# A change to a kernel

A Trainium2 kernel in raw Bass. Each change is traced through the code before it is run; then its result is given, and at the end why.

## The inputs

From the reference program:

~~~python
D_MODEL = 1024
BATCH = 1
SEQ = 512
DEPTH = 1
DEC_BATCH = 8
DEC_SEQ = 1
PAST_LEN = 512
PAGE_SIZE = 128
HEAD_DIM = 64
HEADS_PER_GROUP = 4
DIL_GROUPS = ((128, 1), (512, 4), (2048, 16))
N_ATT_GROUPS = len(DIL_GROUPS)
ATT_WIDTH = N_ATT_GROUPS * HEADS_PER_GROUP * HEAD_DIM
ATT_OUT = HEADS_PER_GROUP * HEAD_DIM
QBLOCK = 128
POOL_WINDOWS = (2, 4, 8, 16)
N_POOL_GROUPS = len(POOL_WINDOWS)
POOL_WIDTH = D_MODEL // 2
POOL_GROUP = POOL_WIDTH // N_POOL_GROUPS
POOL_BUF = max(POOL_WINDOWS) - 1
SSM_WIDTH = D_MODEL // 2
SSM_GROUP_CH = 16
SSM_GROUPS = SSM_WIDTH // SSM_GROUP_CH
SSM_STATE = 64
N_BRANCH = 3
IN_COLS = 3 * ATT_WIDTH + POOL_WIDTH + SSM_WIDTH + N_BRANCH * D_MODEL
SPLIT_POINTS = (ATT_WIDTH, 2 * ATT_WIDTH, 3 * ATT_WIDTH,
                3 * ATT_WIDTH + POOL_WIDTH, 3 * ATT_WIDTH + POOL_WIDTH + SSM_WIDTH)
D_FF = ((8 * D_MODEL + 3 * 256 - 1) // (3 * 256)) * 256
ALPHA = (2 * DEPTH) ** 0.25
BETA = (8 * DEPTH) ** -0.25
LN_EPS = 1e-5
~~~

The reference program's inputs, by name, type and shape:

~~~text
x_prompt: float32 [1, 512, 1024]
x_sample: float32 [8, 1, 1024]
cache_k_w128: float32 [1, 8, 128, 4, 64]
cache_v_w128: float32 [1, 8, 128, 4, 64]
cache_k_w512: float32 [1, 8, 512, 4, 64]
cache_v_w512: float32 [1, 8, 512, 4, 64]
cache_k_w2048: float32 [1, 8, 512, 4, 64]
cache_v_w2048: float32 [1, 8, 512, 4, 64]
state_pool: float32 [1, 8, 15, 512]
state_ssm_re: float32 [1, 8, 32, 64]
state_ssm_im: float32 [1, 8, 32, 64]
w_in: float32 [1, 1024, 6400]
pool_w: float32 [1, 4, 128, 128]
pool_scale: float32 [1, 512]
ssm_lambda_re: float32 [1, 32, 64]
ssm_lambda_im: float32 [1, 32, 64]
ssm_b_re: float32 [1, 32, 64, 16]
ssm_b_im: float32 [1, 32, 64, 16]
ssm_c_re: float32 [1, 32, 16, 64]
ssm_c_im: float32 [1, 32, 16, 64]
ssm_d: float32 [1, 512]
ssm_log_step: float32 [1, 32]
ssm_w_glu: float32 [1, 512, 512]
w_br_att: float32 [1, 256, 1024]
w_br_pool: float32 [1, 512, 1024]
w_br_ssm: float32 [1, 512, 1024]
w_out: float32 [1, 1024, 1024]
ln1_g: float32 [1, 1024]
ln1_b: float32 [1, 1024]
ffn_w_gate: float32 [1, 1024, 2816]
ffn_w_up: float32 [1, 1024, 2816]
ffn_w_down: float32 [1, 2816, 1024]
ln2_g: float32 [1, 1024]
ln2_b: float32 [1, 1024]
~~~

## The kernel

This version passes the check below. Parts that the changes do not touch are left out, as marked.

~~~python
import math
from contextlib import ExitStack
import numpy as np
import concourse.bass as bass
from concourse import mybir
F32 = mybir.dt.float32
F32R = mybir.dt.float32r
I32 = mybir.dt.int32
ALU = mybir.AluOpType
ACT = mybir.ActivationFunctionType
AX = mybir.AxisListType
P = 128
D = 1024
SEQ, DEC = 512, 8
T = SEQ + DEC
HALF = T // 2
KD = D // P
# ... lines 18 to 28 left out
NT = SEQ // P
CH = 8
NC = SEQ // CH
# ... lines 32 to 53 left out
    return 8
def qkv_panel(p):
    n = p - PAN_QKV
# ... lines 57 to 66 stand in the diff
ATT_STEPS = [(h, i) for h in range(HEADS) for i in reversed(range(NT))]
def keys_of(g, i):
    return [kt for kt in range(NT) if kt <= i and (g or kt >= i - 1)]
# ... lines 70 to 72 left out
def inner_steps():
# ... lines 74 to 76 left out
    for hc in range(2):
        if hc:
            where = slots.index((PAN_GLU, 0))
        parts = [[("v_tokens", hc, i)] for i in range(NT)] + [[("k_tokens", hc, i)] for i in range(NT)]
# ... lines 81 to 103 left out
    at = slots.index((PAN_DEC + 2, 0))
# ... lines 105 to 112 left out
def build(nc, ins, outs):
# ... lines 114 to 122 left out
    with ctx:
        ctx.enter_context(nc.allow_non_contiguous_dma(reason="per-feature vectors: one element per partition"))
        place = [((nc.sbuf_base + 31) // 32) * 32]
        def at(name, shape, dt, offset=None):
            size = 4 * int(np.prod(shape[1:]))
            where = place[0] if offset is None else offset
            if offset is None:
                place[0] += (size + 31) // 32 * 32
            return nc.alloc_sbuf_tensor_at(name, shape, dt, offset=where)
# ... lines 132 to 139 left out
        x_hi = at("x_hi", [P, KD, T], F32R, r_xhi)
        x_lo = at("x_lo", [P, KD, T], F32R, r_xlo)
# ... lines 142 to 164 left out
        oldsum = at("oldsum", [P, 4, DEC], F32)
        ein1 = at("ein1", [P, 2, 4, NC], F32)
        dec01 = at("dec01", [P, 4, NC], F32)
        r1, r2, r3 = region(36 * 1024), region(18432), region(16640)
        r_u, r_y, r4 = region(8320), region(8320), region(22784)
        assert place[0] <= nc.sbuf_usable_end, place[0]
        xtok = at("xtok", [P, NT, D], F32, r2)
        xstok = at("xstok", [DEC, D], F32, r3)
        bp = at("bp", [P, 2, 4, CH, 32], F32, r1)
        bt = [at(f"bt{n}", [P, 4, 2, P], F32, r1 + 8192 + 4096 * n) for n in range(2)]
        cp = [at(f"cp{m}", [P, CH + 1, 2, 4, 32], F32, (r1 + 16384, r3)[m]) for m in range(2)]
        kbd = [at(f"kbd{m}", [P, CH, P], F32, (r1 + 25600, r3 + 9216)[m]) for m in range(2)]
        bpc = tg[:, :, :].rearrange("p a b -> p (a b)")[:, 0:CH * P].rearrange("p (k n q c) -> p k n q c", k=CH, n=2, q=4)
        cpc = at("cpc", [P, CH + 1, 2, 4, 16], F32, r_dec)
        t1 = at("t1", [P, 1024], F32, r1 + 29696)
# ... lines 180 to 186 stand in the diff
        dec0 = [at("dec00", [P, 4, NC], F32, r4 + 10752), dec01]
        vsb = at("vsb", [P, 4, 2 * 72], F32, r4 + 11776)
        wrot = at("wrot", [P, 2, 4, NC], F32, r4 + 14080)
        grot = at("grot", [P, 2, 4, NC], F32, r4 + 16128)
        hst = at("hst", [P, 2, 4, 73], F32, r4 + 18176)
        st_out = at("st_out", [36, 2, P], F32, r4 + 20512)
        bbar = at("bbar", [P, 2, 16, 16], F32, r_y)
        cc = at("cc", [P, 2, 16, 16], F32, r_y + 2048)
        h0 = at("h0", [P, 2, DEC, 16], F32, r_y + 4096)
        par = at("par", [P, 34, 16], F32, r_y + 5120)
        braw = at("braw", [P, 2, 16, 16], F32, r1 + 16384)
        craw = at("craw", [P, 2, 4, 2, E], F32, r1 + 18432)
        h0raw = at("h0raw", [P, 2, P], F32, r1 + 22528)
        lrow = at("lrow", [16, 3, P], F32, r1 + 23552)
        srow = at("srow", [16, 2], F32, r1 + 25088)
        u_ssm = at("u_ssm", [P, 4, T], F32, r_u)
        yp_hi = at("yp_hi", [P, 4, T], F32R, r2)
        yp_lo = at("yp_lo", [P, 4, T], F32R, r2 + 8320)
        ys_hi = at("ys_hi", [P, 4, T], F32R, r3)
        ys_lo = at("ys_lo", [P, 4, T], F32R, r3 + 8320)
        q_t = at("q_t", [P, 2, 3, T], F32, r1)
        k_t = at("k_t", [P, 2, 3, T], F32, r1 + 12480)
        v_t = at("v_t", [P, 3, T], F32, r1 + 24960)
        reps = [at("qrep", [32, 3, 256], F32, r1 + 31232), at("krep", [32, 3, 256], F32, r4 + 16384),
# ... lines 211 to 222 left out
        m_hi = at("m_hi", [P, KD, T], F32R, r1)
        m_lo = at("m_lo", [P, KD, T], F32R, r1 + 16640)
# ... lines 225 to 236 left out
        ps = ctx.enter_context(nc.psum_tensor("ps", [P, 8, 512], F32))
# ... lines 238 to 242 left out
        def sem(name):
            if name not in sems:
                sems[name] = ctx.enter_context(nc.semaphore(name))
            return sems[name]
# ... lines 247 to 250 left out
        x_in, par_in, vec_in = sem("x_in"), sem("par_in"), sem("vec_in")
# ... lines 252 to 282 left out
        def _(sp):
            def load(p, slot, src, blocks, wait, rows_of=None):
                if wait is not None:
                    sp.wait_ge(lo_done, wait)
                dst = raw[:, slot, 0:blocks * P].rearrange("p (k n) -> p k n", k=rows_of or blocks)
                sp.dma_start(dst, src).then_inc(raw_full[slot], 16)
            sent = {}
            def store(dst, src, name):
                sent[name] = sent.get(name, 0) + 16
                sp.dma_start(dst, src).then_inc(sem(name), 16)
# ... lines 293 to 299 left out
            for n, (b, c, h) in enumerate(((b_re, c_re, ssm_re), (b_im, c_im, ssm_im))):
# ... lines 301 to 304 left out
            for dst, src in loads:
                sp.dma_start(dst, src).then_inc(par_in, 16)
# ... lines 307 to 311 left out
            for n, vec in enumerate((ln1_g, ln1_b, ln2_g, ln2_b)):
                loads.append((vecs[:, 8 * n:8 * n + 8], vec[0].rearrange("(k p) -> p k", p=P)))
            for dst, src in loads:
# ... lines 315 to 321 stand in the diff
                        sp.dma_start(ust[ct][32 * a:32 * a + 32, q, :, 0:NC],
                                     u_ssm[r, ct, 0:SEQ].rearrange("p (j s c) -> p j s c", j=2, s=4)[:, :, 3 - a, :]
                                     ).then_inc(sem(f"stacked{ct}"), 16)
                    sp.dma_start(ust[ct][0:32, q, 1, NC:], u_ssm[r, ct, SEQ:T]).then_inc(sem(f"stacked{ct}"), 16)
            def cache_load(n):
# ... lines 327 to 329 left out
                sp.dma_start(cbuf[n][0:keys, :, :], src).then_inc(sem(f"cache_in{n}"), 16)
            for p in range(RAW, PAN_OUT):
                load(p, p % RAW, panel_source(p), panel_blocks(p), p - RAW + 1, 2 if p >= PAN_ATTB else None)
                for step in AFTER.get(p - SP_LAG, []) + [x for k in range(8) for x in INNER.get((p - SP_LAG, k), [])]:
                    if step[0] == "ssm_out":
                        ct = step[1]
                        sp.wait_ge(sem("state_staged"), ct + 1)
                        for n, (prompt, sample) in enumerate(((ssmre_p, ssmre_s), (ssmim_p, ssmim_s))):
# ... lines 338 to 341 left out
                    if step == "pool_old":
                        sp.wait_ge(sem("pool_staged"), 1)
                        store(pool_p[0, 0], stage_dec[0:PBUF, :], "pool_sent")
                        store(pool_s[0].rearrange("b s c -> (b s) c"), stage_dec[PBUF:PBUF + DEC, :], "pool_sent")
                    if step[0] in ("v_tokens", "k_tokens"):
                        name, hc, i = step
                        sp.wait_ge(sem(name), NT * hc + i + 1)
                        c = slice(P * hc, P * hc + P)
                        for g in range(N_GROUPS):
                            if g or i == NT - 1:
# ... lines 352 to 354 left out
                                      f"{name}_sent{hc}")
                if p == 10:
# ... lines 357 to 366 stand in the diff
                    for n in range(5):
                        cache_load(n)
                if p == PAN_DEC + 8:
                    sp.wait_ge(sem("reps_done"), 3)
# ... lines 371 to 373 left out
                if p == PAN_DEC + 10:
                    sp.wait_ge(sem("cache_scored"), 1)
                    cache_load(5)
            with sp.Fori(0, KD // 2) as i:
                for j in range(2):
                    load(None, j, v_out[:, :, bass.ds(i * (2 * P) + P * j, P)], 8, i * 2 + (PAN_OUT + j - RAW + 1))
            sp.wait_ge(sem("decode_done"), 1)
            sp.wait_ge(sem("reps_sent"), 16 * 2 * N_GROUPS)
            for n, vec in enumerate((ln2_g, ln2_b)):
                sp.dma_start(gb[:, n, :], vec[0].unsqueeze(0).broadcast_to([P, D])).then_inc(sem("gb_in"), 16)
            with sp.Fori(0, KF) as i:
                for j, view in enumerate((v_gate, v_up)):
                    load(None, j, view[:, :, bass.ds(i * P, P)], 8, i * 2 + (PAN_FF + j - RAW + 1))
            with sp.Fori(0, KD) as i:
                k0 = 0
                for j, blocks in enumerate(DOWN_K):
                    load(None, j % 2, v_down[:, k0:k0 + blocks, bass.ds(i * P, P)], blocks, i * 4 + (PAN_DOWN + j - RAW + 1))
                    k0 += blocks
            for i in range(NT + 1):
                if i in POOL_ADDS:
                    sp.wait_ge(sem("y_added_pool"), POOL_ADDS.index(i) + 1)
                else:
                    sp.wait_ge(sem("y_added"), len([n for n in range(i + 1) if n not in POOL_ADDS]))
# ... lines 397 to 400 left out
            for name, value in sent.items():
                sp.wait_ge(sem(name), value)
        @block.gpsimd
        def _(pool):
# ... lines 405 to 409 left out
            def lo(slot, raw_slot, blocks, n):
                pool.wait_ge(hi_done, n + 1)
                nc.gpsimd.tensor_tensor(w_lo[:, slot, 0:blocks * P], raw[:, raw_slot, 0:blocks * P],
                                        w_hi[:, slot, 0:blocks * P].bitcast(F32), ALU.subtract).then_inc(lo_done, 1)
# ... lines 414 to 465 left out
        def _(pe):
            mm = nc.tensor.matmul
            def tr(out, in_):
                n = in_.partition_size()
                return nc.tensor.transpose(out, in_, ident[0:n, 0:n])
            def multiply(slot, blocks, hi, lo, out_pair, k0=0, first=True, last=True, inner=None,
                         ready=None, middle=None):
                for k in range(blocks):
# ... lines 474 to 476 left out
                    for m, (w, x) in enumerate(((wh, hi), (wh, lo), (wl, hi))):
                        for h in range(2):
                            ins = mm(ps[:, 2 * out_pair + h, 0:HALF], w, x[:, k0 + k, HALF * h:HALF * (h + 1)],
# ... lines 480 to 488 left out
            def panel(p, hi, lo, wait=True):
                pe.wait_ge(lo_done, p + 1)
                if p >= 2:
# ... lines 492 to 509 stand in the diff
                    ins = tr(ps[:, 4, 16 * n:16 * n + 16], lrow[:, n, :])
                ins.then_inc(sem("lam_turned"), 1)
                for n in range(2):
                    for ct in range(4):
                        ins = tr(ps[:, 5 + n, P * ct:P * ct + P], craw[:, n, ct, :, :].rearrange("p g e -> p (g e)"))
                ins.then_inc(sem("c_turned"), 1)
                for n in range(2):
                    ins = tr(ps[:, 7, P * n:P * n + P], h0raw[:, n, :])
                ins.then_inc(sem("h0_turned"), 1)
            def ssm_prep(ct):
                m = ct % 2
                pe.wait_ge(sem("spread"), ct + 1)
                if ct == 0:
                    pe.wait_ge(sem("par_read"), 3)
                    pe.wait_ge(sem("psum_old_read"), 1)
# ... lines 525 to 530 stand in the diff
                        ins = tr(ps[:, 4 + 2 * n + q // 2, P * (k % 4):P * (k % 4) + P],
                                 bp[:, n, q, 4 * half:4 * half + 4, :].rearrange("p k c -> p (k c)"))
                ins.then_inc(sem("bt_turned"), 1)
                pe.wait_ge(sem("bt_copied"), ct + 1)
                for q in range(4):
                    for n in range(2):
                        ins = mm(ps[32 * q:32 * q + 32, 4, 0:256], bp[:, n, q, 0, :], cp[m][:, 0:CH, n, q, :],
# ... lines 538 to 556 stand in the diff
                m = ct % 2
# ... lines 558 to 563 stand in the diff
                for t in range(CH):
                    for n in range(2):
                        for q in range(4):
                            r = slice(32 * q, 32 * q + 32)
                            mm(ps[r, 4, NC * t:NC * t + NC], cp[m][:, t + 1, n, q, :], hst[:, n, q, 0:NC],
                               start=False, stop=n == 1, skip_group_check=True)
                for q in range(4):
                    for n in range(2):
                        ins = mm(ps[32 * q:32 * q + 32, 5, 0:DEC], cp[m][:, 0, n, q, :], hst[:, n, q, 65:73],
                                 start=n == 0, stop=n == 1)
                ins.then_inc(sem("y_formed"), 1)
                for n in range(2):
                    ins = tr(ps[0:36, 6, P * n:P * n + P], hfin[:, n, :])
                ins.then_inc(sem("state_turned"), 1)
            def pool_old():
# ... lines 579 to 583 left out
                for g in range(4):
                    ins = mm(ps[:, 4, DEC * g:DEC * g + DEC], spool[0:120, P * g:P * g + P], wsel[0:120, g, :],
                             start=True, stop=True)
                ins.then_inc(sem("psum_old"), 1)
                for g in range(4):
                    ins = tr(ps[0:PBUF + DEC, 5, P * g:P * g + P], upool[:, g, 16 + SEQ - PBUF:16 + T])
                ins.then_inc(sem("pool_turned"), 1)
            def pool_mix():
                for g in range(4):
                    pe.wait_ge(sem("diff_done"), g + 1)
# ... lines 594 to 599 stand in the diff
                        ins = mm(ps[:, 4 + 2 * (g % 2) + h, 0:HALF], poolw[:, g, :],
                                 upool[:, g, 16 + HALF * h:16 + HALF * (h + 1)], start=True, stop=True)
                    ins.then_inc(sem("pool_mixed"), 1)
            def v_tokens(hc, i):
                pe.wait_ge(drained[(PAN_QKV + 9 * hc + 8) % 2], (PAN_QKV + 9 * hc + 8) // 2 + 1)
                pe.wait_ge(drained[(PAN_QKV + 9 * hc + 7) % 2], (PAN_QKV + 9 * hc + 7) // 2 + 1)
                if hc == 0:
                    pe.wait_ge(sem("y_read"), 4)
                    pe.wait_ge(sem("state_staged"), 4)
                else:
                    pe.wait_ge(sem("o_split"), 8)
                for g in range(N_GROUPS):
                    ins = tr(ps[:, 4 + i, P * g:P * g + P], v_t[:, g, P * i:P * i + P])
                ins.then_inc(sem("v_turned"), 1)
            def k_tokens(hc, i):
                pe.wait_ge(sem("v_tokens"), NT * hc + i + 1)
                for g in range(N_GROUPS):
                    if g or i == NT - 1:
                        ins = tr(ps[:, 4 + i, P * g:P * g + P], k_t[:, hc, g, P * i:P * i + P])
# ... lines 619 to 672 left out
            def scores(n, g):
                h, i = ATT_STEPS[n]
                r = slice(64 * (h % 2), 64 * (h % 2) + 64)
                if n % 8 == 0 and g == 0:
                    pe.wait_ge(sem("k_tokens"), NT * (n // 8 + 1))
# ... lines 678 to 683 left out
            def probs(n, m):
# ... lines 685 to 692 left out
                if m < len(quads):
                    for j, _ in enumerate(quads[m]):
                        c = P * (4 * m + j)
                        ins = tr(ps[:, 7, P * j:P * j + P], sc[:, n % 2, c:c + P])
                    ins.then_inc(sem("pt_turned"), 1)
                if m >= 1:
                    if m == 1 and n >= 1:
                        pe.wait_ge(sem("o_split"), n)
                    for j, (g, kt) in enumerate(quads[m - 1]):
                        ins = mm(ps[r, 6, 0:P], v_tok[:, kt, g, 64 * h:64 * h + 64],
# ... lines 703 to 705 left out
            todo = {"turn_params": turn_params, "ssm_prep": ssm_prep, "ssm_in": ssm_in, "ssm_out": ssm_out,
                    "pool_old": pool_old, "pool_mix": pool_mix, "v_tokens": v_tokens, "k_tokens": k_tokens,
# ... lines 708 to 710 left out
            def run(step):
                name, args = (step[0], step[1:]) if isinstance(step, tuple) else (step, ())
                if name in todo:
# ... lines 714 to 720 stand in the diff
                if p == PAN_GLU:
                    pe.wait_ge(sem("gelu_split_done"), 4)
                if p == PAN_SSMBR + 1:
                    pe.wait_ge(sem("ys_split"), 4)
                rows_of = (x_hi, x_lo)
# ... lines 726 to 733 left out
            for p in range(PAN_ATTB, PAN_OUT):
                pe.wait_ge(lo_done, p + 1)
                for o in range(4):
                    n = OUT_ATTB + 4 * (p - PAN_ATTB) + o
                    pe.wait_ge(drained[n % 2], n // 2)
                    for k in range(2):
                        wh, wl = (w[:, p % RING, 512 * k + P * o:512 * k + P * o + P] for w in (w_hi, w_lo))
                        for m, (w, x) in enumerate(((wh, ya_hi), (wh, ya_lo), (wl, ya_hi))):
                            for h in range(2):
                                ins = mm(ps[:, 2 * (n % 2) + h, 0:HALF], w, x[:, k, HALF * h:HALF * (h + 1)],
# ... lines 744 to 752 left out
            for c in range(KD):
# ... lines 754 to 759 left out
                multiply(p % RING, 8, m_hi, m_lo, n % 2, ready=sem("m_split") if c == 0 else None,
# ... lines 761 to 769 left out
            with pe.Fori(0, KF // 2) as i:
                for j in range(4):
# ... lines 772 to 776 left out
                    multiply((PAN_FF + j) % RING, 8, x_hi, x_lo, j, ready=sem("x1_split") if j == 0 else None
                             ).then_inc(panel_done, 1)
            pe.wait_ge(sem("f_split"), KF)
            def turn(o, read, free):
# ... lines 781 to 784 left out
                tr(ps[0:DEC, 5 + 2 * o, 0:P], tw[:, o, SEQ:T]).then_inc(sem("z_turned"), 1)
            def down_turn(i, first):
                for o in range(2):
                    k0 = 0
                    for j, blocks in enumerate(DOWN_K):
# ... lines 790 to 803 left out
        def _(act):
            A = nc.scalar.activation
            def hi(slot, raw_slot, blocks, n, turn, used=None):
# ... lines 807 to 809 left out
                A(w_hi[:, slot, 0:blocks * P], raw[:, raw_slot, 0:blocks * P], ACT.Copy).then_inc(hi_done, 1)
            def hi_static(p):
# ... lines 812 to 826 stand in the diff
                A(par[:, 6, :], par[:, 4, :], ACT.Sin).then_inc(sem("sin_done"), 1)
                A(par[:, 7, :], par[:, 5, :], ACT.Sin).then_inc(sem("sin_done"), 1)
            def evacuate(p):
# ... lines 830 to 833 left out
                if p < PAN_POOL:
                    u = u_ssm[:, p, 0:SEQ].rearrange("p (s c) -> p c s", s=CH)
                    A(u[:, 0:32, :], ps[:, b, 0:256].rearrange("p (c s) -> p c s", s=CH), ACT.Copy)
                    A(u[:, 32, 0:4], ps[:, b, 256:260], ACT.Copy)
                    A(u[:, 32, 4:8], ps[:, b + 1, 0:4], ACT.Copy)
                    A(u[:, 33:64, :], ps[:, b + 1, 4:252].rearrange("p (c s) -> p c s", s=CH), ACT.Copy)
                    A(u_ssm[:, p, SEQ:T], ps[:, b + 1, 252:260], ACT.Copy).then_inc(drained[p % 2], 1)
                elif p < PAN_POOLG:
                    A(rows(upool[:, p - PAN_POOL, 16:16 + T]), pair(p % 2), ACT.Copy).then_inc(drained[p % 2], 1)
# ... lines 843 to 857 left out
                elif p < PAN_GLU:
# ... lines 859 to 861 left out
                    if kind == 2 and hc == 1 and g == 0:
                        act.wait_ge(sem("v_turned"), NT)
                        act.wait_ge(sem("decode_kept"), 3)
                    dst = (q_t[:, hc, g, :], k_t[:, hc, g, :], v_t[:, g, :])[kind]
                    A(rows(dst), pair(p % 2), ACT.Copy).then_inc(drained[p % 2], 1)
# ... lines 867 to 871 left out
            def ssm_prep(ct):
                act.wait_ge(sem("powers_done"), ct + 1)
                if ct >= 1:
                    act.wait_ge(sem("k_formed"), ct)
                if ct >= 2:
                    act.wait_ge(sem("y_formed"), ct - 1)
                for g in range(2):
                    r = slice(64 * g, 64 * g + 64)
                    A(bp[r].rearrange("p n q k c -> p (n q) k c")[:, :, :, 16 * g:16 * g + 16],
                      bpc[r].rearrange("p k n q c -> p (n q) k c"), ACT.Copy)
                    ins = A(cp[ct % 2][r].rearrange("p k n q c -> p (k n q) c")[:, :, 16 * g:16 * g + 16],
                            cpc[r].rearrange("p k n q c -> p (k n q) c"), ACT.Copy)
                ins.then_inc(sem("spread"), 1)
                act.wait_ge(sem("bt_turned"), ct + 1)
                for n in range(2):
                    for half in range(2):
                        ins = A(bt[n][:, 2 * half:2 * half + 2, :, :].rearrange("p q k c -> p (q k c)"),
                                ps[:, 4 + 2 * n + half, :], ACT.Copy)
                ins.then_inc(sem("bt_copied"), 1)
            def ssm_in(ct):
# ... lines 892 to 898 stand in the diff
                    act.wait_ge(sem(f"state_sent{ct - 1}"), 64)
                A(st_out[:, :, :], ps[0:36, 6, 0:256].rearrange("p (n c) -> p n c", n=2), ACT.Copy).then_inc(sem("state_staged"), 1)
# ... lines 901 to 903 left out
            def high_rows(dst, ct, scale):
                A(dst[:, ct, 0:SEQ].rearrange("p (c s) -> p c s", s=CH),
                  u_ssm[:, ct, 0:SEQ].rearrange("p (s c) -> p c s", s=CH), ACT.Copy, scale=scale)
                return A(dst[:, ct, SEQ:T], u_ssm[:, ct, SEQ:T], ACT.Copy, scale=scale)
# ... lines 908 to 912 left out
            def pool_old():
                act.wait_ge(sem("pool_turned"), 1)
                A(stage_dec[0:PBUF + DEC, :], ps[0:PBUF + DEC, 5, :], ACT.Copy).then_inc(sem("pool_staged"), 1)
            def pool_mix():
                for g in range(4):
                    act.wait_ge(sem("pool_scaled"), g + 1)
                    A(yp_hi[:, g, :], tw[:, g % 2, :], ACT.Copy).then_inc(sem("pool_high"), 1)
            def v_tokens(hc, i):
                act.wait_ge(sem("v_turned"), NT * hc + i + 1)
                A(v_tok[:, i, :, P * hc:P * hc + P], ps[:, 4 + i, 0:384].rearrange("p (g c) -> p g c", g=3),
                  ACT.Copy).then_inc(sem("v_tokens"), 1)
            def k_tokens(hc, i):
                act.wait_ge(sem("k_turned"), NT * hc + i + 1)
# ... lines 926 to 928 left out
                A(k_tok[:, i, g0:3, :], ps[:, 4 + i, P * g0:384].rearrange("p (g c) -> p g c", c=P),
                  ACT.Copy).then_inc(sem("k_tokens"), 1)
            def decode_rep(n):
# ... lines 932 to 934 left out
                A(reps[n][:, 2, :], ps[0:32, b + 1, 0:256], ACT.Copy).then_inc(sem("reps_done"), 1)
            def decode_softmax():
# ... lines 937 to 941 left out
                A(pt32[0:32, 2, :], ps[0:32, 5, 64:96], ACT.Copy).then_inc(sem("p_copied"), 1)
# ... lines 943 to 953 left out
            def probs(n, m):
# ... lines 955 to 957 left out
                if m < len(quads):
# ... lines 959 to 962 left out
                    A(ptr[:, turned % 2, 0:P * k], ps[:, 7, 0:P * k], ACT.Copy).then_inc(sem("pt_copied"), 1)
                else:
                    act.wait_ge(sem("pt_used"), turned)
                    r = slice(64 * (h % 2), 64 * (h % 2) + 64)
                    A(ya_hi[r, h // 2, P * i:P * i + P], ps[r, 6, 0:P], ACT.Copy).then_inc(sem("o_high"), 1)
            t1_row = tw[:, 0, :]
            t2_row = tw[:, 1, :]
            todo = {"ssm_prep": ssm_prep, "ssm_in": ssm_in, "ssm_out": ssm_out, "v_tokens": v_tokens, "k_tokens": k_tokens,
# ... lines 971 to 979 left out
            for p in range(PAN_OUT):
# ... lines 981 to 985 left out
                if p >= PAN_ATTB:
                    for n in range(4 * (p - PAN_ATTB), 4 * (p - PAN_ATTB) + 4):
                        act.wait_ge(sem("m_summed"), n + 1)
                        A(m_hi[:, n, :], z[:, n, :], ACT.Copy, scale=0.5).then_inc(sem("m_high"), 1)
# ... lines 990 to 1018 left out
            for c in range(KD):
# ... lines 1020 to 1022 left out
                A(x_hi[:, c, :], z[:, c, :], ACT.Copy).then_inc(sem("x1_high"), 1)
# ... lines 1024 to 1040 left out
            def to_rows(o, output):
# ... lines 1042 to 1044 left out
                A(zdec[:, c], ps[0:DEC, 5 + 2 * o, 0:P], ACT.Copy).then_inc(drained[2 + o], 1)
# ... lines 1046 to 1064 left out
            for t in range(NT + 1):
                row, n = (ztok[:, t, :], P) if t < NT else (zdec[:, :], DEC)
                A(row, row, ACT.Identity, bias=rn[0:n, 1, t:t + 1], scale=rn[0:n, 0, t:t + 1]).then_inc(sem("y_normed"), 1)
        @block.vector
        def _(dve):
# ... lines 1070 to 1074 left out
                ins.then_inc(sem("dve_seq"), 1)
                dve.wait_ge(sem("dve_seq"), count[0])
            def tell(ins, name):
                told[name] = told.get(name, 0) + 1
                ins.then_inc(sem(name), 1)
                dve.wait_ge(sem(name), told[name])
            def cmul(out_r, out_i, a, s_r, s_i, conj, u, w, part):
                tt = V.tensor_tensor
                tt(u, a, s_r, ALU.mult)
# ... lines 1084 to 1094 stand in the diff
            (TMP, TMP2, TMP3, COS, LBR, LBI, CFR, CFI, L2R, L2I, L4R, L4I, L8R, L8I, PR, PI, A8, TH, KI, NUM, NUM2,
             W1, W2, W3, W4) = range(8, 33)
            def v(n):
# ... lines 1098 to 1101 left out
            def turn_params():
# ... lines 1103 to 1115 left out
                tell(V.tensor_copy(h0[:, :, :, :], ps[:, 7, 0:256].rearrange("p (n b a) -> p n b a", n=2, b=DEC)), "par_read")
# ... lines 1117 to 1120 left out
            def params():
# ... lines 1122 to 1195 left out
            def powers(ct):
# ... lines 1197 to 1225 left out
                link(V.tensor_copy(dec0[ct % 2][:, :, :], v(A8)[:, aq].unsqueeze(2).broadcast_to([P, 4, NC])))
                tell(V.memset(dec0[ct % 2][:, :, 0:1], 0.0), "powers_done")
            def ssm_prep(ct):
                dve.wait_ge(sem("k_formed"), ct + 1)
                for q in range(4):
                    r = slice(32 * q, 32 * q + 32)
                    ins = V.tensor_copy(kbd[ct % 2][r, :, 32 * q:32 * q + 32],
                                        ps[r, 4, 0:256].rearrange("p (j c) -> p j c", j=CH))
                    if q < 3:
# ... lines 1235 to 1241 stand in the diff
                    dve.wait_ge(sem("state_turned"), ct)
                w1, w2 = (x[:, 0:8 * NC].rearrange("p (n q c) -> p n q c", n=2, q=4) for x in (t1, t2))
                e_r, e_i = (ein[ct % 2][:, n, :, :].unsqueeze(1).broadcast_to([P, 2, 4, NC]) for n in range(2))
                def part(x, n):
                    return x[:, n]
                both = vsb[:, :, :].rearrange("p q (n c) -> p n q c", n=2)
                cmul(wrot[:, 0], wrot[:, 1], both[:, :, :, 0:NC], e_r, e_i, True, w1, w2, part)
                d0 = dec0[ct % 2][:, :, :].rearrange("p q c -> p (q c)")
                for n in range(2):
                    link(V.tensor_tensor_scan(grot[:, n, :, :].rearrange("p q c -> p (q c)"), d0,
                                              wrot[:, n, :, :].rearrange("p q c -> p (q c)"), 0.0, ALU.mult, ALU.add))
                cmul(hst[:, 0, :, 1:65], hst[:, 1, :, 1:65], grot[:, :, :, :], e_r, e_i, False, w1, w2, part)
                for n in range(2):
                    L = (LBR, LBI)[n]
                    d = (t1, t2)[n][:, 0:64].rearrange("p (n b q) -> p n b q", n=2, q=4)
                    ins = V.tensor_tensor(d, h0[:, :, :, aq],
                                          par[:, L, aq].unsqueeze(1).unsqueeze(1).broadcast_to([P, 2, DEC, 4]), ALU.mult)
                link(ins)
                u, w = (x[:, 0:64].rearrange("p (n b q) -> p n q b", n=2, q=4) for x in (t1, t2))
                V.tensor_tensor(hst[:, 0, :, 65:73], u[:, 0], w[:, 1], ALU.subtract)
                link(V.tensor_tensor(hst[:, 1, :, 65:73], u[:, 1], w[:, 0], ALU.add))
                link(V.tensor_tensor(hst[:, 0, :, 65:73], hst[:, 0, :, 65:73], vsb[:, :, 64:72], ALU.add))
                link(V.tensor_tensor(hst[:, 1, :, 65:73], hst[:, 1, :, 65:73], vsb[:, :, 136:144], ALU.add))
                tell(V.tensor_copy(hfin[:, :, :].rearrange("p n (j q) -> p n q j", q=4), hst[:, :, :, 64:73]), "h_done")
            def ssm_out(ct):
# ... lines 1267 to 1289 left out
            def pool_old():
# ... lines 1291 to 1301 left out
            def pool_diff():
                dve.wait_ge(sem("pool_turned"), 1)
                for g, w in enumerate(POOL_W):
# ... lines 1305 to 1315 left out
                    link(V.scalar_tensor_tensor(upool[:, g, 16 + SEQ:16 + T], oldsum[:, g, :], 1.0 / w,
                                                upool[:, g, 16 + SEQ:16 + T], ALU.mult, ALU.subtract))
                    link(V.scalar_tensor_tensor(upool[:, g, 32:16 + SEQ], tot[:, 16:SEQ], 1.0 / w,
                                                upool[:, g, 32:16 + SEQ], ALU.mult, ALU.subtract))
                    tell(V.tensor_tensor(upool[:, g, 16:32], small[:, 16:32], upool[:, g, 16:32], ALU.subtract), "diff_done")
            def pool_mix():
                for g in range(4):
                    dve.wait_ge(sem("pool_mixed"), g + 1)
                    tell(V.tensor_scalar(rows(tw[:, g % 2, :]), pair(2 + g % 2), pscale[:, g:g + 1], None, ALU.mult),
# ... lines 1325 to 1332 stand in the diff
                dve.wait_ge(sem("v_turned"), NT * (hc + 1))
                for n, src in enumerate((q_t[:, hc, :, SEQ:T], k_t[:, hc, :, SEQ:T], v_t[:, :, SEQ:T])):
                    tell(V.tensor_copy(dexp[:, n, hc, :, :].rearrange("p g (b h) -> p g b h", h=4),
                                       src.unsqueeze(3).broadcast_to([P, 3, DEC, 4])), "decode_kept")
# ... lines 1337 to 1419 left out
            def probs(n, m):
# ... lines 1421 to 1425 left out
                tell(V.tensor_tensor(ya_lo[r, h // 2, P * i:P * i + P], ps[r, 6, 0:P],
                                     ya_hi[r, h // 2, P * i:P * i + P].bitcast(F32), ALU.subtract), "o_split")
# ... lines 1428 to 1438 left out
            def att_branch(p):
                for n in range(4 * (p - PAN_ATTB), 4 * (p - PAN_ATTB) + 4):
# ... lines 1441 to 1444 left out
                        dve.wait_ge(panel_done, p + 1)
                    V.scalar_tensor_tensor(rows(tw[:, b, :]), rows(tga[:, n, :]), 1.0, pair(b), ALU.add, ALU.mult
# ... lines 1447 to 1455 stand in the diff
                t = tg[:, n % 2, :]
                link(V.scalar_tensor_tensor(u_ssm[:, n, 0:SEQ].rearrange("p (s c) -> p c s", s=CH),
                                            t[:, 0:SEQ].rearrange("p (c s) -> p c s", s=CH), 1.0,
# ... lines 1459 to 1465 stand in the diff
                    "decode_softmax": lambda _: decode_softmax(), "decode_out": lambda _: decode_out(), "bias": bias,
                    "scores": scores, "normalise": normalise, "probs": probs}
            def run(step):
                name, args = (step[0], step[1:]) if isinstance(step, tuple) else (step, ())
                if name in todo:
                    todo[name](*args)
# ... lines 1472 to 1499 left out
            for c in range(KD):
                p, b = PAN_OUT + c, (OUT_OUT + c) % 2
                x_c = [x[:, c, :].bitcast(F32) for x in (x_hi, x_lo)]
                if c < 4:
                    if c == 0:
                        dve.wait_ge(sem("m_high"), KD)
# ... lines 1506 to 1536 left out
            stt(rows(rstd), pair(3), 1.0 / D, rows(off), ALU.mult, ALU.subtract).then_inc(drained[3], 1)
# ... lines 1538 to 1544 left out
            with dve.Fori(0, KF // 2) as i:
                for j in range(2):
# ... lines 1547 to 1554 left out
                    V.scalar_tensor_tensor(f_lo[:, c, :], tw[:, j:j + 1, :], 0.5, f_hi[:, c, :].bitcast(F32), ALU.mult,
                                           ALU.subtract).then_inc(sem("f_split"), 1)
# ... lines 1557 to 1606 left out
    arrays, ins, outs = {}, [], []
# ... lines 1608 to 1616 left out
~~~

## The check

Each version is built for the chip and then run in the instruction-level simulator with its race detector on. The run must end, and the outputs must be finite and agree with the reference within bounds. A version can fail by a data race, a semaphore race, a deadlock, NaN or inf, wrong values, a read of memory that it has not written, or a refusal by the build. The simulator fills memory that was never written with NaN and refuses most reads of bytes that still belong to an earlier tile.

## Change 1, to the kernel above

~~~diff
--- before.py
+++ after.py
@@ -57,10 +57,10 @@
     return (n % 9) // 3, n % 3, n // 9
 AFTER = {
     -1: ["turn_params", "params", ("powers", 0)],
-    8: ["pool_old", ("ssm_prep", 0), ("powers", 1)], 9: [("ssm_in", 0)], 10: ["pool_diff"], 12: [("ssm_prep", 1)],
-    14: [("ssm_out", 0), ("powers", 2)], 15: ["pool_mix", ("ssm_in", 1)],
-    16: [("ssm_prep", 2)], 17: [("ssm_out", 1), ("powers", 3)], 18: [("ssm_in", 2)], 19: [("ssm_prep", 3)],
-    20: [("ssm_out", 2)], 21: [("ssm_in", 3)], 23: [("ssm_out", 3)],
+    9: ["pool_old", ("powers", 1), ("ssm_prep", 0)], 10: [("ssm_in", 0), ("scan", 0)], 11: ["pool_diff"],
+    12: [("ssm_prep", 1), ("powers", 2)], 13: [("ssm_in", 1), ("ssm_out", 0)], 14: ["pool_mix"], 15: [("scan", 1)],
+    16: [("ssm_prep", 2), ("powers", 3)], 17: [("ssm_in", 2), ("ssm_out", 1)], 18: [("scan", 2)],
+    19: [("ssm_prep", 3)], 20: [("ssm_in", 3), ("ssm_out", 2)], 21: [("scan", 3)], 23: [("ssm_out", 3)],
     24: [("gelu", 0)], 25: [("gelu", 1)], 26: [("gelu", 2)], 27: [("gelu", 3)], 28: ["gelu_split"], 29: ["bias"],
     53: ["decode_consts"],
 }
@@ -180,7 +180,9 @@
         t2 = tw[:, :, :].rearrange("p a b -> p (a b)")
         wide = [a[:, 0:SEQ + 16] for a in (t1, t2)]
         spool = at("spool", [120, 512], F32, r1 + 33792)
-        ust = [at(f"ust{ct}", [P, 4, 2, NC + DEC], F32, b) for ct, b in enumerate((r2, r1 + 33792, r4, r4 + 2304))]
+        ust23 = at("ust23", [P, 2, 4, 2, NC + DEC], F32, r4)
+        ust = [at(f"ust{ct}", [P, 4, 2, NC + DEC], F32, b) for ct, b in enumerate((r2, r1 + 33792))] + [
+            ust23[:, ct, :, :, :] for ct in range(2)]
         poolw = at("poolw", [P, 4, P], F32, r3 + 13312)
         upool = at("upool", [P, 4, 16 + T], F32, r4)
         ein = [at("ein0", [P, 2, 4, NC], F32, r4 + 8704), ein1]
@@ -315,7 +317,7 @@
                 sp.dma_start(dst, src).then_inc(vec_in, 16)
             assert len(loads) == N_VEC
             def stack(ct):
-                sp.wait_ge(sem("stack_zeros"), ct + 1)
+                sp.wait_ge(sem("stack_zeros"), min(ct, 2) + 1)
                 for q in range(4):
                     r = slice(32 * q, 32 * q + 32)
                     for a in range(4):
@@ -357,10 +359,11 @@
                     sp.wait_ge(drained[0], 2)
                     sp.wait_ge(drained[1], 2)
                     stack(0)
-                if p == 13:
+                if p == 12:
                     stack(1)
-                if p == 19:
+                if p == 17:
                     stack(2)
+                if p == 20:
                     stack(3)
                 if p == PAN_DEC + 6:
                     sp.wait_ge(sem("o_split"), len(ATT_STEPS))
@@ -492,18 +495,18 @@
                     pe.wait_ge(drained[p % 2], p // 2)
                 multiply(p % RING, panel_blocks(p), hi, lo, p % 2, inner=p)
             pe.wait_ge(consts, 2)
-            for c in range(KD):
-                if c == 0:
-                    pe.wait_ge(x_in, 16 * (NT + 1))
-                if c >= 4:
-                    pe.wait_ge(sem("x_split"), c - 3)
-                for i in range(NT):
-                    ins = tr(ps[:, 4 + c % 4, P * i:P * i + P], xtok[:, i, P * c:P * c + P])
+            for i in range(NT):
+                pe.wait_ge(sem(f"x_in{i}"), 16)
+                for c in range(KD):
+                    ins = tr(ps[:, 2 * i + c // 4, P * (c % 4):P * (c % 4) + P], xtok[:, i, P * c:P * c + P])
                 ins.then_inc(sem("x_turned"), 1)
+            pe.wait_ge(x_in, 16)
+            pe.wait_ge(sem("x_split"), 1)
             for c in range(KD):
                 ins = tr(ps[:, 0, DEC * c:DEC * c + DEC], xstok[0:DEC, P * c:P * c + P])
             ins.then_inc(sem("x_turned"), 1)
             def turn_params():
+                pe.wait_ge(sem("x_split"), NT)
                 pe.wait_ge(par_in, 16 * N_PAR)
                 pe.wait_ge(sem("steps_spread"), 1)
                 for n in range(3):
@@ -525,6 +528,12 @@
                     pe.wait_ge(sem("pool_staged"), 1)
                 else:
                     pe.wait_ge(sem("v_copied"), ct)
+                    pe.wait_ge(sem("k_copied"), ct)
+                if ct == 2:
+                    pe.wait_ge(sem("pool_scaled"), 4)
+                if ct >= 2:
+                    pe.wait_ge(sem("y_read"), ct - 1)
+                    pe.wait_ge(sem("state_staged"), ct - 1)
                 for n in range(2):
                     for k in range(CH):
                         q, half = k // 2, k % 2
@@ -538,19 +547,13 @@
                                  start=n == 0, stop=n == 1)
                 ins.then_inc(sem("k_formed"), 1)
             def ssm_in(ct):
-                pe.wait_ge(sem("k_copied"), ct + 1)
-                if ct >= 1:
-                    pe.wait_ge(sem("y_read"), ct)
-                    pe.wait_ge(sem("state_staged"), ct)
-                    if ct == 1:
-                        pe.wait_ge(sem("pool_scaled"), 4)
                 pe.wait_ge(sem(f"stacked{ct}"), 16 * 20)
-                pe.wait_ge(sem("stack_zeros"), ct + 1)
                 for q in range(4):
                     for n in range(2):
-                        mm(ps[:, 4 + q, 72 * n:72 * n + 72], bt[n][:, q, 0, :], ust[ct][:, q, 1, :],
+                        c = 144 * (q % 2) + 72 * n
+                        mm(ps[:, 6 + q // 2, c:c + 72], bt[n][:, q, 0, :], ust[ct][:, q, 1, :],
                            start=True, stop=False, skip_group_check=True)
-                        ins = mm(ps[:, 4 + q, 72 * n:72 * n + NC], bt[n][:, q, 1, :], ust[ct][:, q, 0, 0:NC],
+                        ins = mm(ps[:, 6 + q // 2, c:c + NC], bt[n][:, q, 1, :], ust[ct][:, q, 0, 0:NC],
                                  start=False, stop=True, skip_group_check=True)
                 ins.then_inc(sem("v_formed"), 1)
             def ssm_out(ct):
@@ -558,6 +561,12 @@
                 pe.wait_ge(sem("h_done"), ct + 1)
                 if ct < 3:
                     pe.wait_ge(sem("k_copied"), ct + 2)
+                    pe.wait_ge(sem("v_copied"), ct + 2)
+                else:
+                    pe.wait_ge(sem("y_read"), ct)
+                    pe.wait_ge(sem("state_staged"), ct)
+                if ct == 2:
+                    pe.wait_ge(sem("y_read"), ct)
                 for j in range(CH):
                     mm(ps[:, 4, NC * j:512], kbd[m][:, j, :], u_ssm[:, ct, 0:NC * (CH - j)],
                        start=j == 0, stop=False, skip_group_check=True)
@@ -594,6 +603,7 @@
                     if g == 0:
                         pe.wait_ge(sem("y_read"), 1)
                         pe.wait_ge(sem("state_staged"), 1)
+                        pe.wait_ge(sem("v_copied"), 2)
                     if g >= 2:
                         pe.wait_ge(sem("pool_scaled"), g - 1)
                     for h in range(2):
@@ -714,7 +724,7 @@
                     todo[name](*args)
             for step in AFTER[-1]:
                 run(step)
-            pe.wait_ge(sem("x_split"), KD + 1)
+            pe.wait_ge(sem("x_split"), NT + 1)
             for p in range(PAN_ATTB):
                 if p == PAN_POOLB:
                     pe.wait_ge(sem("pool_split"), 4)
@@ -812,15 +822,16 @@
                 if p < PAN_END:
                     hi(p % RING, p % RAW, panel_blocks(p), p, 16 * (p // RAW + 1), p - RING + 1 if p >= RING else None)
             for i in range(NT):
-                act.dma_start(xtok[:, i, :], x_prompt[0, P * i:P * i + P, :]).then_inc(x_in, 16)
+                act.dma_start(xtok[:, i, :], x_prompt[0, P * i:P * i + P, :]).then_inc(sem(f"x_in{i}"), 16)
             act.dma_start(xstok[:, :], x_sample.rearrange("b s d -> (b s) d")).then_inc(x_in, 16)
+            for i in range(NT):
+                act.wait_ge(sem("x_turned"), i + 1)
+                A(x_hi[:, :, P * i:P * i + P], ps[:, 2 * i:2 * i + 2, :].rearrange("p b (c t) -> p (b c) t", t=P), ACT.Copy
+                  ).then_inc(sem("x_high"), 1)
+            act.wait_ge(sem("x_turned"), NT + 1)
+            A(x_hi[:, :, SEQ:T], ps[:, 0, 0:DEC * KD].rearrange("p (c b) -> p c b", b=DEC), ACT.Copy).then_inc(sem("x_high"), 1)
             for p in range(2):
                 hi_static(p)
-            for c in range(KD):
-                act.wait_ge(sem("x_turned"), c + 1)
-                A(x_hi[:, c, 0:SEQ], ps[:, 4 + c % 4, :], ACT.Copy).then_inc(sem("x_high"), 1)
-            act.wait_ge(sem("x_turned"), KD + 1)
-            A(x_hi[:, :, SEQ:T], ps[:, 0, 0:DEC * KD].rearrange("p (c b) -> p c b", b=DEC), ACT.Copy).then_inc(sem("x_high"), 1)
             hi_static(2)
             def params():
                 act.wait_ge(sem("angle_done"), 1)
@@ -892,7 +903,7 @@
                 act.wait_ge(sem("v_formed"), ct + 1)
                 if ct >= 1:
                     act.wait_ge(sem("h_done"), ct)
-                A(vsb[:, :, :], ps[:, 4:8, 0:144], ACT.Copy).then_inc(sem("v_copied"), 1)
+                A(vsb[:, :, :].rearrange("p (b q) c -> p b (q c)", b=2), ps[:, 6:8, 0:288], ACT.Copy).then_inc(sem("v_copied"), 1)
             def ssm_out(ct):
                 act.wait_ge(sem("state_turned"), ct + 1)
                 if ct >= 1:
@@ -1084,11 +1095,11 @@
                 link(tt(w, a, s_i, ALU.mult))
                 tt(out_r, part(u, 0), part(w, 1), ALU.add if conj else ALU.subtract)
                 link(tt(out_i, part(u, 1), part(w, 0), ALU.subtract if conj else ALU.add))
-            for c in range(KD):
-                dve.wait_ge(sem("x_high"), c + 1)
-                tell(V.tensor_tensor(x_lo[:, c, 0:SEQ], ps[:, 4 + c % 4, :], x_hi[:, c, 0:SEQ].bitcast(F32), ALU.subtract),
-                     "x_split")
-            dve.wait_ge(sem("x_high"), KD + 1)
+            for i in range(NT):
+                dve.wait_ge(sem("x_high"), i + 1)
+                tell(V.tensor_tensor(x_lo[:, :, P * i:P * i + P], ps[:, 2 * i:2 * i + 2, :].rearrange("p b (c t) -> p (b c) t", t=P),
+                                     x_hi[:, :, P * i:P * i + P].bitcast(F32), ALU.subtract), "x_split")
+            dve.wait_ge(sem("x_high"), NT + 1)
             tell(V.tensor_tensor(x_lo[:, :, SEQ:T], ps[:, 0, 0:DEC * KD].rearrange("p (c b) -> p c b", b=DEC),
                                  x_hi[:, :, SEQ:T].bitcast(F32), ALU.subtract), "x_split")
             LR, LI, ST, MAG, RED, RHALF, SIN, SHALF = range(8)
@@ -1235,7 +1246,7 @@
                         link(ins)
                     else:
                         tell(ins, "k_copied")
-            def ssm_in(ct):
+            def scan(ct):
                 aq = slice(4 * ct, 4 * ct + 4)
                 dve.wait_ge(sem("v_copied"), ct + 1)
                 if ct >= 1:
@@ -1325,8 +1336,7 @@
                          "pool_scaled")
                     dve.wait_ge(sem("pool_high"), g + 1)
                     tell(V.tensor_tensor(yp_lo[:, g, :], tw[:, g % 2, :], yp_hi[:, g, :].bitcast(F32), ALU.subtract), "pool_split")
-                for ct in (2, 3):
-                    tell(V.memset(ust[ct][:, :, 1, NC:], 0.0), "stack_zeros")
+                tell(V.memset(ust23[:, :, :, 1, NC:], 0.0), "stack_zeros")
             def v_tokens(hc, i):
                 if i < NT - 1:
                     return
@@ -1447,9 +1457,14 @@
                                            ).then_inc(drained[b], 1)
                     dve.wait_ge(drained[b], v // 2 + 1)
                     tell(V.tensor_tensor(z[:, n, :], z[:, n, :], tw[:, b, :], ALU.add), "m_summed")
-                    dve.wait_ge(sem("m_high"), n + 1)
-                    V.scalar_tensor_tensor(m_lo[:, n, :], z[:, n, :], 0.5, m_hi[:, n, :].bitcast(F32), ALU.mult,
-                                           ALU.subtract).then_inc(sem("m_split"), 1)
+                    if n > 0:
+                        m_low(n - 1)
+                    if n == KD - 1:
+                        m_low(n)
+            def m_low(n):
+                dve.wait_ge(sem("m_high"), n + 1)
+                V.scalar_tensor_tensor(m_lo[:, n, :], z[:, n, :], 0.5, m_hi[:, n, :].bitcast(F32), ALU.mult,
+                                       ALU.subtract).then_inc(sem("m_split"), 1)
             def glu(p):
                 n = p - PAN_GLU
                 dve.wait_ge(drained[p % 2], p // 2 + 1)
@@ -1459,7 +1474,7 @@
                                             u_ssm[:, n, 0:SEQ].rearrange("p (s c) -> p c s", s=CH), ALU.add, ALU.mult))
                 tell(V.scalar_tensor_tensor(u_ssm[:, n, SEQ:T], t[:, SEQ:T], 1.0, u_ssm[:, n, SEQ:T], ALU.add, ALU.mult),
                      "glu_used")
-            todo = {"turn_params": turn_params, "params": params, "powers": powers, "ssm_prep": ssm_prep, "ssm_in": ssm_in,
+            todo = {"turn_params": turn_params, "params": params, "powers": powers, "ssm_prep": ssm_prep, "scan": scan,
                     "ssm_out": ssm_out, "gelu": gelu, "gelu_split": gelu_split, "pool_old": pool_old,
                     "pool_diff": pool_diff, "pool_mix": pool_mix, "v_tokens": v_tokens, "decode_consts": decode_consts,
                     "decode_own": decode_own, "decode_spread": decode_spread, "decode_scores": lambda _: decode_scores(),
~~~

### Trace

1. Hunks in order. AFTER: SSM steps re-timed, "scan" split off "ssm_in", powers(1) ahead of ssm_prep(0). ust23: one tensor at r4 for ust[2], ust[3]. SP: stack waits min(ct,2)+1, stacks at p = 12, 17, 20. PE: x turned per token tile into banks 2i, 2i+1 on x_in{i}; sample into bank 0; turn_params waits x_split; ssm_prep gains waits; ssm_in loses waits and uses banks 6, 7; ssm_out and pool_mix gain waits. ACT: x split per tile, ahead of hi_static; vsb copy reshaped. DVE: x_lo per tile, scan, one memset, m_low delayed.

2. Input counts. `act.dma_start(xtok[:, i, :], ...)` raises x_in{i} to 16, one transfer per semaphore; PE waits 16 on each. x_in gets only xstok's 16. x_turned, x_high and x_split each reach NT+1 = 5, and the waits ask for i+1, then 5. Printed uses of the old 9 are all rewritten. Hidden waits on these names cannot be read.

3. Input banks. i=0 fills banks 0 and 1 (c=0..3 at columns 0..511 of bank 0, c=4..7 in bank 1), i=1 fills 2 and 3, i=3 fills 6 and 7. ACT's view `"p b (c t) -> p (b c) t"` has strides 512 and 128, which merge to [P,8,128]. No bank is reused until the sample, which waits x_split 1; DVE signals that after x_high 1, so ACT and DVE have both left bank 0. Does turn_params meet a reader in banks 4 to 7? `pe.wait_ge(sem("x_split"), NT)` covers tiles 2 and 3. Panel 0 waits 5.

4. ACT order. hi_static(0), (1) now follow the x copies. The x path needs consts and x DMAs, not hi_done, and PE's panel waits come after x_split 5. No cycle.

5. ust23. Bytes per partition: 2·4·2·72·4 = 4608, and ust[3] starts at 2304, as before. The slices are 4-D views, indexed as [rows, q, :, 0:NC]. The memset covers columns NC: of j=1 for both; it follows DVE's wait pool_mixed 4, so PE has finished with upool beneath. Its tell is the third stack_zeros (formerly ct 2 and 3 gave the third and fourth), matching min(ct,2)+1 = 3. PE's dropped wait on stack_zeros is carried by SP: the stack DMAs issue after it, and PE waits 320 on stacked{ct}.

6. PE by hand, step 9: pool_old, then ssm_prep(0) in banks 4 to 7 after par_read, psum_old_read, pool_staged. bt_copied 1 is waited inside. Step 10, ssm_in(0): banks 6, 7. Was k_copied needed? That read is of bank 4 alone, and ACT's reads of 6, 7 ended at bt_copied. The dropped wait is harmless.

7. ssm_in layout: q=3, n=1 gives c = 144+72 = 216, ending at 288, in bank 7. Each group's start=True clears the bank's written bits, but the group's accumulating matmul follows at once, before the next start, so no open group loses its bits. The Trainium skill (PSUM) says the clear touches bits, not data. vsb as `"p (b q) c -> p b (q c)"` is [P,2,288], element order q%2, n, c. It matches.

8. Step 12, ssm_prep(1): v_copied 1 frees 6, 7; k_copied 1 frees 4; bank 5 was freed at bt_copied 1. Step 13: ssm_in(1) in 6, 7; ssm_out(0) waits h_done 1 (scan(0) at 10), k_copied 2, v_copied 2, then writes 4, 5 and turns state in 6. ACT's ssm_in(1) waits h_done 1 before vsb, then ssm_out(0): same order as PE, no cycle.

9. Step 14, pool_mix: banks 4 to 7 need y_read 1, state_staged 1, v_copied 2; all present. yp_hi overwrites ust[0] in r2, read by ssm_in(0) earlier on PE; pool_scaled follows pool_mixed. Step 16, ssm_prep(2): pool_scaled 4, y_read 1, state_staged 1, v_copied 2. Step 17: ssm_in(2), then ssm_out(1) with h_done 2, k_copied 3, v_copied 3; y_read 1 was taken at 16.

10. Last trip. Step 19: y_read 2, state_staged 2, v_copied 3, k_copied 3. Step 20: ssm_in(3), then ssm_out(2) with k_copied 4, v_copied 4. Step 23: ssm_out(3) with h_done 4, y_read 3, state_staged 3. Every reader of 4 to 7 is ahead of the next writer.

11. DVE buffers. scan(1) at 15 waits state_turned 1 before hst, hfin. powers(2) at 12 writes ein[0], dec0[0] after scan(0) at 10; powers(3) at 16 after scan(1). tw: pool_mix waits pool_high before scan(1) writes it. ACT rewrites cp[0] at 16 after y_formed 1.

12. powers(1) now precedes DVE's ssm_prep(0), whose k_formed wait implied spread 1. Does powers(1) overwrite bpc and cpc while ACT reads? Its waits are among left-out lines. No deadlock comes from the move: PE's k_formed 1 needs nothing from DVE after pool_old. The race stays an unsettled risk, not a finding.

13. SP. stack(1) at p=12 follows load(12); stack_zeros 2 is raised in a left-out line. stack(2) at p=17 follows load(17) and needs pool_mix of step 14. stack(3) at p=20 needs nothing new. The stores of ssm_out run SP_LAG later; spacing 13, 17, 20, 23 is no tighter than 14, 17, 20, 23. SP_LAG is not shown; with a positive lag no stack waits behind its own consumer.

14. m_low. n=0 skips, n=1 does m_low(0), n=7 does m_low(6) and m_low(7): eight m_split. ACT gives m_high n+1 after m_summed n+1 with no need of m_split, so no cycle. z[:, n] is not rewritten in between; m_lo is only written later than before.

15. Weighing: printed waits order the moved bank accesses of the x turns, `ssm_prep`, `ssm_in`, `ssm_out` and `pool_mix`. The riskiest new access is ssm_out's state transpose into bank 6 just after ssm_in, closed by `pe.wait_ge(sem("v_copied"), ct + 2)`. What remains is powers(1) against the spread copies (race) and hidden counts (deadlock), neither shown. The forecast is a pass.

Verdict before the run: it passes the check (chance of passing: 79 in 100).

### Result

The version passed the check.

## Why change 1 passed

A near version failed with a data race:

~~~text
PsumBankConflict: PSUM bank conflict (core 0): PE WRITE(ps) and the earlier DVE READ(ps) both use PSUM bank 4, partitions 0-31, and nothing orders them: the earlier instruction is DVE instruction #288 and engine PE is only synchronized with DVE instructions through #287.
Prior Instruction I-8030 : DVE TensorCopy wait:S[k_formed]>=1 out=[dt.float32@kbd0_83_set:[[1024, 32], [128, 8], [1, 32]]] in=[dt.float32@ps_set+2048:[[4096, 32], [1, 256]]]  update:S[dve_seq]++1
[cut]
~~~

From that version to this one:

~~~diff
--- before.py
+++ after.py
@@ -529,4 +529,5 @@
                 else:
                     pe.wait_ge(sem("v_copied"), ct)
+                    pe.wait_ge(sem("k_copied"), ct)
                 if ct == 2:
                     pe.wait_ge(sem("pool_scaled"), 4)
~~~

The weak place is PSUM bank 4 between `ssm_prep(0)` and `ssm_prep(1)`. DVE copies `ps[r, 4, 0:256]` into `kbd[0]` after `k_formed` 1, and PE next writes bank 4 in the transposes of `ssm_prep(1)`. The passing kernel above had `pe.wait_ge(sem("k_copied"), ct + 1)` at the head of `ssm_in(ct)`, which stood before `ssm_prep(ct + 1)` in PE's order. Change 1 removes it, because `ssm_in` now writes only banks 6 and 7, and adds `pe.wait_ge(sem("k_copied"), ct)` to `ssm_prep`.

`pe.wait_ge(sem("v_copied"), ct)` cannot replace it. That count is raised by ACT after `v_formed`, a chain of PE and ACT that DVE's copy does not enter.

The near version lacks just this line. Its message names DVE instruction #288, I-8030, the `TensorCopy` to `kbd0_83_set` waiting on `k_formed` 1, and says that PE is synchronized with DVE only through #287. The PE writer is cut off; it is likely a bank 4 transpose of `ssm_prep(1)`.

The deciding rule is in the message and the Trainium skill's page on PSUM: two engines on one bank and quadrant must be ordered, whatever the addresses. No chip run is shown.

The trace in hindsight. Step 8 decided it: "k_copied 1 frees 4" names the line that the near version lacks, and step 6 rightly finds the wait removed from `ssm_in` needless there. Step 15 ranks the bank 6 transpose as riskiest; the near run failed in bank 4, which step 8 had closed.

Steps 2, 12 and 13 rested on left-out lines: other uses of the x counts, the waits of `powers`, the second `stack_zeros` and SP_LAG. Step 11 also took the write of `ein` by `powers` from lines not printed. In the simulator the pass settles the doubt over `powers(1)` and the spread copies, and the hidden counts, for this schedule.

To carry over. To carry over, as a check: when a wait is moved off a step because that step no longer writes a PSUM bank, find the next writer of the bank on that engine and check that it waits, directly or through a chain, for each engine still reading it, since one reader's semaphore says nothing of another's read unless the signalling engine had waited for that read first.
